# A change to a kernel

A Trainium2 kernel in Tile. Each change is traced through the code before it is run; then its result is given, and at the end why.

## The inputs

From the reference program:

~~~python
D_MODEL = 2048
BATCH = 1
SEQ = 256
DEPTH = 1
DEC_BATCH = 8
DEC_SEQ = 8
PAST_LEN = 1024
PAGE_SIZE = 128
A_HEADS = 8
A_DK = 128
A_DV = 128
A_WIDTH = A_HEADS * A_DV
A_CHUNK = 64
B_HEADS = 8
Q_RANK = 512
KV_RANK = 512
NOPE_DIM = 128
ROPE_DIM = 64
V_DIM = 128
B_WIDTH = B_HEADS * V_DIM
ROPE_THETA = 10000.0
MLA_SCALE = (NOPE_DIM + ROPE_DIM) ** -0.5
Q_BLOCK = 128
D_FF = 4 * D_MODEL
EPS = 1e-6
IN_SIZES = (A_HEADS * A_DK, A_HEADS * A_DK, A_HEADS * A_DV, A_WIDTH, Q_RANK, KV_RANK, ROPE_DIM, D_MODEL, D_MODEL)
IN_COLS = 3 * A_HEADS * A_DK + A_WIDTH + Q_RANK + KV_RANK + ROPE_DIM + 2 * D_MODEL
kernel_name = "hgrn2_mla_gated_hybrid_step"
~~~

The reference program's inputs, by name, type and shape:

~~~text
x_prompt: float32 [1, 256, 2048]
x_sample: float32 [8, 8, 2048]
c_prompt: float32 [1, 2048]
c_sample: float32 [8, 2048]
cache_ckv: float32 [1, 80, 128, 512]
cache_kpe: float32 [1, 80, 128, 64]
state_hgrn: float32 [1, 8, 8, 128, 128]
page_table: int32 [8, 8]
w_ada: float32 [1, 2048, 12288]
b_ada: float32 [1, 12288]
g_pre_mix: float32 [1, 2048]
g_post_mix: float32 [1, 2048]
g_pre_mlp: float32 [1, 2048]
g_post_mlp: float32 [1, 2048]
w_in: float32 [1, 2048, 9280]
lb_logits: float32 [2, 1024]
g_hgrn_norm: float32 [1, 1024]
w_a_out: float32 [1, 1024, 2048]
g_q_norm: float32 [1, 512]
w_q_up: float32 [1, 512, 1536]
g_kv_norm: float32 [1, 512]
w_kv_up: float32 [1, 512, 2048]
w_b_out: float32 [1, 1024, 2048]
w_o: float32 [1, 2048, 2048]
w_up: float32 [1, 2048, 8192]
w_down: float32 [1, 8192, 2048]
~~~

## The kernel

This version passes the check below. Parts that the changes do not touch are left out, as marked.

~~~python
from contextlib import ExitStack
import concourse.bass as bass
import concourse.tile as tile
from concourse import mybir
from concourse._compat import with_exitstack
F32 = mybir.dt.float32
F32R = mybir.dt.float32r
I32 = mybir.dt.int32
U8 = mybir.dt.uint8
AF = mybir.ActivationFunctionType
ALU = mybir.AluOpType
AX = mybir.AxisListType
PSUM = bass.MemoryType.PSUM
DRAM = bass.MemoryType.DRAM
D = 2048
NP = 256
NB = 8
NT = 8
NS = NB * NT
N = NP + NS
P = 128
KF = D // P
NH = 8
DK = 128
RANK = 512
RF = RANK // P
ROPE = 64
DFF = 4 * D
EPS = 1e-6
SCALE = (128 + ROPE) ** -0.5
PAST = 1024
LEVELS = (32, 16, 8, 4, 2, 1)
C_ONES, C_ROT, C_FOLD = 0, 128, 256
C_COS, C_SIN, C_SCAN, C_CAUS = 320, 640, 960, 1280
C_NEW, C_VM, C_PEXP, C_PR, C_E9, C_END = 1408, 1920, 1924, 2052, 2053, 2062
def _consts():
# ... lines 37 to 48 left out
    pos = np.concatenate([np.arange(NP), np.tile(PAST + np.arange(NT), NB)]).astype(np.float32)
    ang = (pos[None, :] * inv[:, None]).astype(np.float32).astype(np.float64)
    c[:, C_COS:C_COS + N] = np.tile(np.cos(ang), (4, 1))
    c[:, C_SIN:C_SIN + N] = np.tile(np.sin(ang), (4, 1))
# ... lines 53 to 72 left out
    return c, masks, np.eye(P, dtype=np.float32)
# ... lines 74 to 83 left out
):
    nc = tc.nc
    dbg = dbg or {}
    def dump(name, ap):
        if name in dbg:
            nc.sync.dma_start(out=dbg[name], in_=ap)
    w_ada, w_in, w_a_out, w_q_up = w_ada[0], w_in[0], w_a_out[0], w_q_up[0]
    w_kv_up, w_b_out, w_o, w_up, w_down = w_kv_up[0], w_b_out[0], w_o[0], w_up[0], w_down[0]
    const = ctx.enter_context(tc.tile_pool(name="const", bufs=1))
    wraw = ctx.enter_context(tc.tile_pool(name="wraw", bufs=3))
    whl = ctx.enter_context(tc.tile_pool(name="whl", bufs=3))
    adap = ctx.enter_context(tc.tile_pool(name="adap", bufs=1))
    acc = ctx.enter_context(tc.tile_pool(name="acc", bufs=4, space=PSUM))
    aux = ctx.enter_context(tc.tile_pool(name="aux", bufs=4, space=PSUM))
    dram = ctx.enter_context(tc.tile_pool(name="dram", bufs=1, space=DRAM))
    cst = const.tile([P, C_END], F32, name="cst")
    ident = const.tile([P, P], F32, name="ident")
    lmask = const.tile([P, len(LEVELS), P], U8, name="lmask")
# ... lines 102 to 106 left out
    def bank(pool=None):
        if pool is acc:
            return acc.tile([P, 512], F32, name="acc")
        return aux.tile([P, 512], F32, name="aux")
    def log_exp_tables(after):
        with tc.issue_after(after.ins):
            nc.scalar.preload_act_table_set("natural_log_exp_and_others")
    def mm(out, lhsT, rhs, start, stop):
        nc.tensor.matmul(out, lhsT=lhsT, rhs=rhs, start=start, stop=stop)
    def transpose(out, in_, k):
        nc.tensor.transpose(out=out, in_=in_, identity=ident[:k, :k])
    def mul(out, a, b, eng=None):
        (eng or nc.vector).tensor_tensor(out=out, in0=a, in1=b, op=ALU.mult)
    def add(out, a, b, eng=None):
        (eng or nc.vector).tensor_tensor(out=out, in0=a, in1=b, op=ALU.add)
    def sub(out, a, b, eng=None):
        (eng or nc.vector).tensor_tensor(out=out, in0=a, in1=b, op=ALU.subtract)
    def split(hi, lo, src):
        nc.scalar.copy(out=hi, in_=src)
        sub(lo, src, hi.bitcast(F32))
    def bc(ap, shape):
        return ap.broadcast_to(shape)
    def load_w(w2d, k0, nk, c0, ncols):
        raw = wraw.tile([P, 2048], F32, name="raw")
        rv = raw[:, 0:nk * ncols].rearrange("p (k c) -> p k c", c=ncols)
        nc.sync.dma_start(
            out=rv, in_=w2d[k0 * P:(k0 + nk) * P, c0:c0 + ncols].rearrange("(k p) c -> p k c", p=P))
        return raw, rv
    def split_w(rv, k0, nk, ncols):
        hi = whl.tile([P, 1024], F32R, name="whi")
        lo = whl.tile([P, 1024], F32R, name="wlo")
        hv = hi[:, 0:nk * ncols].rearrange("p (k c) -> p k c", c=ncols)
        lv = lo[:, 0:nk * ncols].rearrange("p (k c) -> p k c", c=ncols)
        split(hv, lv, rv[:, k0:k0 + nk])
        return hv, lv
    def mm3(out, wh, wl, xh, xl, start, stop):
        mm(out, wh, xh, start, False)
        mm(out, wh, xl, False, False)
        mm(out, wl, xh, False, stop)
    side = {"work": None, "per": 0}
    def advance(n):
        for _ in range(n):
            if side["work"] is not None and next(side["work"], 1) == 1:
                side["work"] = None
    def finish_side():
        while side["work"] is not None:
            advance(1)
    hook = {"every": 0, "n": 0}
    def tick():
        if hook["every"]:
            hook["n"] += 1
            if hook["n"] % hook["every"] == 0:
                next(ada_steps, None)
        advance(side["per"])
    def gemm(w2d, kt0, nkt, c0, xh, xl):
        ps = [bank(acc), bank(acc)]
        for r0 in range(0, nkt, 8):
            raw, rv = load_w(w2d, kt0 + r0, 8, c0, 256)
            for s in range(2):
                hv, lv = split_w(rv, 4 * s, 4, 256)
                for k in range(4):
                    kk = r0 + 4 * s + k
                    for m in range(2):
                        ms = slice(m * P, (m + 1) * P)
                        mm3(ps[m][:, 0:N], hv[:, k, ms], lv[:, k, ms], xh[:, kk], xl[:, kk],
                            kk == 0, kk == nkt - 1)
            tick()
        return ps
    def rstd_of(x, tmp, r):
        nc.scalar.activation(out=tmp, in_=x, func=AF.Ln)
        nc.scalar.activation(out=r, in_=tmp, func=AF.Exp, scale=-0.5)
        mul(tmp, r, r)
        mul(tmp, tmp, x)
        nc.vector.tensor_scalar(out=tmp, in0=tmp, scalar1=-0.5, scalar2=1.5, op0=ALU.mult, op1=ALU.add)
        mul(r, r, tmp)
    def mean_eps(out, ps, n):
        nc.vector.tensor_scalar(out=out, in0=ps, scalar1=1.0 / n, scalar2=EPS, op0=ALU.mult, op1=ALU.add)
    mod = const.tile([P, 96, 9], F32, name="mod")
    vec = const.tile([P, 192], F32, name="vec")
    lbv = const.tile([P, 3, 8], F32, name="lbv")
    cT = const.tile([P, KF, 32], F32, name="cT")
    pidx = const.tile([P, NB], I32, name="pidx")
    V_GPM, V_GPO, V_GPL, V_GPD, V_LB, V_GH, V_GQ, V_GKV, V_BA = 0, 16, 32, 48, 64, 80, 88, 92, 96
    def pool(name, bufs=1, side="left"):
        return tc.tile_pool(name=name, bufs=bufs, side=side, reuse_waits="tile")
    pstack = ExitStack()
    ppool = pstack.enter_context(pool("ppool", 1, "right"))
    part = ppool.tile([P, 4, 2, N], F32, name="part")
    init = ExitStack()
    ip = init.enter_context(tc.tile_pool(name="init", bufs=1, side="right", reuse_waits="tile"))
    ca = ip.tile([P, 2, P], F32, name="ca")
    nc.sync.dma_start(out=ca[:, 0], in_=c_sample.rearrange("b (f c) -> (b f) c", c=P))
    nc.sync.dma_start(out=ca[0:KF, 1], in_=c_prompt.rearrange("o (f c) -> (o f) c", c=P))
    nc.sync.dma_start(out=ident, in_=eye)
    sc_ = ip.tile([P, 2, P], F32, name="sc_")
    nc.vector.memset(cT, 0.0)
    ps = bank()
    for i, n in ((0, P), (1, KF)):
        nc.scalar.activation(out=sc_[0:n, i], in_=ca[0:n, i], func=AF.Sigmoid)
        mul(sc_[0:n, i], sc_[0:n, i], ca[0:n, i])
        transpose(ps[:, i * P:i * P + n], sc_[0:n, i], n)
    nc.vector.tensor_copy(out=cT[:, :, 0:1], in_=ps[:, P:P + KF].rearrange("p (f o) -> p f o", o=1))
    nc.vector.tensor_copy(out=cT[:, :, 1:9], in_=ps[:, 0:P].rearrange("p (b f) -> p f b", f=KF))
    def vcol(base, f):
        return vec[:, base + f:base + f + 1]
    def ada_gen():
        for cc in (4, 0, 5, 1, 6, 2, 7, 3) + tuple(range(8, 24)):
            ps = bank()
            for r0 in range(0, KF, 4):
                raw, rv = load_w(w_ada, r0, 4, cc * 512, 512)
                for k in range(4):
                    mm(ps[32 * k:32 * (k + 1)], cT[:, r0 + k], rv[:, k], r0 == 0, r0 == KF - 4)
                if r0 == KF - 4:
                    row = adap.tile([P, 512], F32, name="adarow")
                    nc.scalar.copy(out=row, in_=ps)
                    p2 = bank()
                    for j in range(4):
                        mm(p2[:, j * 9:(j + 1) * 9], row[:, j * P:(j + 1) * P], cst[:, C_E9:C_E9 + 9], True, True)
                    add(mod[:, 4 * cc:4 * cc + 4], p2[:, 0:36].rearrange("p (j c) -> p j c", c=9),
                        bc(vec[:, V_BA + 4 * cc:V_BA + 4 * cc + 4, None], [P, 4, 9]))
                yield
    ada_steps = ada_gen()
    for _ in range(3):
        next(ada_steps)
    nc.scalar.dma_start(out=cst, in_=consts)
    vrow = ip.tile([96, P], F32, name="vrow")
    brow = ip.tile([96, P], F32, name="brow")
    for src, r0, n in ((g_pre_mix, V_GPM, 16), (g_post_mix, V_GPO, 16), (g_pre_mlp, V_GPL, 16),
                       (g_post_mlp, V_GPD, 16), (lb_logits, V_LB, 16), (g_hgrn_norm, V_GH, 8),
                       (g_q_norm, V_GQ, 4), (g_kv_norm, V_GKV, 4)):
        nc.scalar.dma_start(out=vrow[r0:r0 + n], in_=src.rearrange("o (r c) -> (o r) c", c=P))
    nc.scalar.dma_start(out=brow, in_=b_ada.rearrange("o (r c) -> (o r) c", c=P))
    ptab = ip.tile([8, NB], I32, name="ptab")
    nc.scalar.dma_start(out=ptab, in_=page_table.rearrange("b g -> g b"))
    ps = bank()
    transpose(ps[:, 0:96], vrow, 96)
    transpose(ps[:, 96:192], brow, 96)
    nc.scalar.copy(out=vec, in_=ps[:, 0:192])
    def late_init():
        mraw = ip.tile([P, len(LEVELS), P], F32, name="mraw")
        nc.scalar.dma_start(out=mraw, in_=masks)
        nc.vector.tensor_copy(out=lmask, in_=mraw)
        l0, l1 = vec[:, V_LB:V_LB + 8], vec[:, V_LB + 8:V_LB + 16]
        lm = ip.tile([P, 3, 8], F32, name="lm")
        nc.vector.tensor_tensor(out=lm[:, 2], in0=l0, in1=l1, op=ALU.max)
        sub(lm[:, 0], l0, lm[:, 2])
        sub(lm[:, 1], l1, lm[:, 2])
        nc.scalar.activation(out=lm[:, 0:2], in_=lm[:, 0:2], func=AF.Exp)
        add(lm[:, 2], lm[:, 0], lm[:, 1])
        nc.vector.reciprocal(out=lm[:, 2], in_=lm[:, 2])
        mul(lbv[:, 0], lm[:, 0], lm[:, 2])
        nc.vector.tensor_scalar(out=lbv[:, 1], in0=lbv[:, 0], scalar1=-1.0, scalar2=1.0, op0=ALU.mult, op1=ALU.add)
        ptf = ip.tile([8, NB], F32, name="ptf")
        nc.vector.tensor_copy(out=ptf, in_=ptab)
        ps = bank()
        mm(ps[:, 0:NB], cst[0:8, C_PEXP:C_PEXP + P], ptf, True, True)
        pif = ip.tile([P, NB], F32, name="pif")
        nc.vector.tensor_scalar(out=pif, in0=ps[:, 0:NB], scalar1=16.0, scalar2=cst[:, C_PR:C_PR + 1],
                                op0=ALU.mult, op1=ALU.add)
        nc.vector.tensor_copy(out=pidx, in_=pif)
    def mod_gain(m0, g0, plus_one, f0=0, nf=KF):
        v = mod[:, m0 + f0:m0 + f0 + nf]
        if plus_one:
            nc.vector.tensor_scalar(out=v, in0=v, scalar1=1.0, scalar2=None, op0=ALU.add)
        mul(v, v, bc(vec[:, g0 + f0:g0 + f0 + nf, None], [P, nf, 9]))
    def smp(t):
        return t[:, :, NP:N].rearrange("p f (b t) -> p f b t", t=NT)
    def mods(m0, f0, nf):
        return bc(mod[:, m0 + f0:m0 + f0 + nf, 1:9, None], [P, nf, NB, NT])
    SH1, SC1, GT1, SH2, SC2, GT2 = 0, 16, 32, 48, 64, 80
    oA = dram.tile([P, NH, N], F32, name="oA")
    oB = dram.tile([P, NH, N], F32, name="oB")
    hstack = ExitStack()
    hpool = hstack.enter_context(pool("hpool"))
    hh = hpool.tile([P, KF, N], F32R, name="hh")
    hl = hpool.tile([P, KF, N], F32R, name="hl")
    kstack = ExitStack()
    keep = kstack.enter_context(pool("keep"))
    ckvT = keep.tile([P, RF, N], F32, name="ckvT")
    kpeT = keep.tile([P, N], F32, name="kpeT")
    ckvs = keep.tile([NS, RANK], F32, name="ckvs")
    xsm = x_sample.rearrange("b t d -> (b t) d")
    TOK = ((0, 0, P), (1, P, P), (2, NP, NS))
    qst_stack = ExitStack()
    mq = qst_stack.enter_context(pool("mq"))
    qst = mq.tile([P, 6, NB, NS], F32, name="qst")
    lrstack = ExitStack()
    lr = lrstack.enter_context(pool("lr"))
    kvd = ckvT
    qn = lr.tile([P, RF, N], F32, name="qn")
    qd = qn
    kr = lr.tile([P, N], F32, name="kr")
    def partial(q, cols, outs):
        raw = wraw.tile([P, 2048], F32, name="raw")
        rv = raw.rearrange("p (k c) -> p k c", c=512)
        rows = w_in[q * 512:(q + 1) * 512]
        if cols[1] == cols[0] + 256:
            nc.sync.dma_start(out=rv, in_=rows[:, cols[0]:cols[0] + 512].rearrange("(k p) c -> p k c", p=P))
        else:
            for i, c0 in enumerate(cols):
                nc.sync.dma_start(out=rv[:, :, 256 * i:256 * (i + 1)],
                                  in_=rows[:, c0:c0 + 256].rearrange("(k p) c -> p k c", p=P))
        ps = [bank(acc) for _ in range(4)]
        for s in range(2):
            hv, lv = split_w(rv, 2 * s, 2, 512)
            for k in range(2):
                kk = 4 * q + 2 * s + k
                for m in range(4):
                    ms = slice(m * P, (m + 1) * P)
                    mm3(ps[m][:, 0:N], hv[:, k, ms], lv[:, k, ms], hh[:, kk], hl[:, kk],
                        kk % 4 == 0, kk % 4 == 3)
        for m in range(4):
            if q == 0:
                nc.scalar.copy(out=outs[m], in_=ps[m][:, 0:N])
            else:
                add(outs[m], outs[m], ps[m][:, 0:N])
    def partial_kpe(q):
        raw, rv = load_w(w_in, 4 * q, 4, 5120, 64)
        hi = whl.tile([P, 1024], F32R, name="whi")
        lo = whl.tile([P, 1024], F32R, name="wlo")
        hv = hi[:, 0:512].rearrange("p (k o c) -> p k o c", o=2, c=64)
        lv = lo[:, 0:512].rearrange("p (k o c) -> p k o c", o=2, c=64)
        split(hv, lv, bc(rv[:, :, None, :], [P, 4, 2, 64]))
        ps = bank(acc)
        for k in range(4):
            ks = slice(k * P, (k + 1) * P)
            mm3(ps[:, 0:N], hi[:, ks], lo[:, ks], hh[:, 4 * q + k], hl[:, 4 * q + k], k == 0, k == 3)
        if q == 0:
            nc.scalar.copy(out=kr, in_=ps[:, 0:N])
        else:
            add(kr, kr, ps[:, 0:N])
    def steps(q, n):
        if q < 3:
            for _ in range(n):
                next(ada_steps)
    with pool("xp") as xp:
        hraw = xp.tile([P, KF, N], F32, name="hraw")
        xt = [xp.tile([P, D], F32, name=f"xt{i}") for i in range(3)]
        junk = xp.tile([P, D], F32, name="junk")
        ssq = xp.tile([P, 3], F32, name="ssq")
        rr = xp.tile([P, 3], F32, name="rr")
        tt = xp.tile([P, 3], F32, name="tt")
        for i, t0, n in TOK:
            nc.sync.dma_start(out=xt[i][0:n], in_=x_prompt[0, t0:t0 + n] if i < 2 else xsm)
            if i == 0:
                next(ada_steps)
        nc.vector.memset(ssq, 1.0)
        for i, t0, n in TOK:
            sq_ = nc.scalar.activation(out=junk[0:n], in_=xt[i][0:n], func=AF.Square, accum_out=ssq[0:n, i:i + 1])
        log_exp_tables(sq_)
        mean_eps(ssq, ssq, D)
        rstd_of(ssq, tt, rr)
        for i, t0, n in TOK:
            nc.vector.tensor_scalar(out=xt[i][0:n], in0=xt[i][0:n], scalar1=rr[0:n, i:i + 1], scalar2=None,
                                    op0=ALU.mult)
        for f in range(KF):
            ps = bank()
            fs = slice(f * P, (f + 1) * P)
            for i, t0, n in TOK:
                transpose(ps[:, t0:t0 + n], xt[i][0:n, fs], n)
            nc.scalar.copy(out=hraw[:, f], in_=ps[:, 0:N])
            if f % 4 == 3:
                next(ada_steps)
        late_init()
        for q in range(4):
            f0 = 4 * q
            mod_gain(SC1, V_GPM, True, f0, 4)
            hs = hraw[:, f0:f0 + 4]
            mul(smp(hs), smp(hs), mods(SC1, f0, 4), nc.gpsimd)
            add(smp(hs), smp(hs), mods(SH1, f0, 4), nc.gpsimd)
            for f in range(f0, f0 + 4):
                nc.vector.tensor_scalar(out=hraw[:, f, 0:NP], in0=hraw[:, f, 0:NP], scalar1=mod[:, SC1 + f, 0:1],
                                        scalar2=mod[:, SH1 + f, 0:1], op0=ALU.mult, op1=ALU.add)
            split(hh[:, f0:f0 + 4], hl[:, f0:f0 + 4], hs)
            partial(q, (4608, 4864), [kvd[:, f] for f in range(4)])
            steps(q, 2)
            partial(q, (4096, 4352), [qd[:, f] for f in range(4)])
            steps(q, 2)
            partial_kpe(q)
            partial(q, (0, 1024), [part[:, 0, 0], part[:, 0, 1], part[:, 1, 0], part[:, 1, 1]])
            steps(q, 2)
            partial(q, (2048, 3072), [part[:, 2, 0], part[:, 2, 1], part[:, 3, 0], part[:, 3, 1]])
            steps(q, 2)
        dump("h", hraw)
    init.close()
    with pool("lr2", 2) as lr2:
        for t, g0, dst in ((kvd, V_GKV, ckvT), (qd, V_GQ, qn)):
            sq = lr2.tile([P, RF, N], F32, name="lrsq")
            mul(sq, t, t)
            ps = bank()
            for f in range(RF):
                mm(ps[:, 0:N], ones, sq[:, f], f == 0, f == RF - 1)
            xx = lr2.tile([P, N], F32, name="lrx")
            tm = lr2.tile([P, N], F32, name="lrm")
            r = lr2.tile([P, N], F32, name="lrr")
            mean_eps(xx, ps[:, 0:N], RANK)
            rstd_of(xx, tm, r)
            for f in range(RF):
                nc.vector.scalar_tensor_tensor(out=dst[:, f], in0=t[:, f], scalar=vcol(g0, f), in1=r,
                                               op0=ALU.mult, op1=ALU.mult)
        ps = bank()
        mm(ps[:, 0:N], rot, kr, True, True)
        k2 = lr2.tile([P, N], F32, name="k2")
        mul(k2, ps[:, 0:N], sin)
        mul(kpeT, kr, cos)
        add(kpeT, kpeT, k2)
        for i, t0, n in TOK:
            ps = bank()
            for f in range(RF):
                transpose(ps[0:n, f * P:(f + 1) * P], ckvT[:, f, t0:t0 + n], P)
            if i < 2:
                ct = lr2.tile([P, RANK], F32, name="ctok")
                nc.scalar.copy(out=ct, in_=ps)
                nc.scalar.dma_start(out=ckv_p[0, 0, t0:t0 + n], in_=ct)
            else:
                nc.scalar.copy(out=ckvs, in_=ps[0:NS])
                nc.scalar.dma_start(out=ckv_s[0].rearrange("b t c -> (b t) c"), in_=ckvs)
        ps = bank()
        for i, t0, n in TOK:
            transpose(ps[0:n, i * 64:(i + 1) * 64], kpeT[0:64, t0:t0 + n], 64)
        kt = lr2.tile([P, 3, 64], F32, name="ktok")
        nc.scalar.copy(out=kt[:, 0:2], in_=ps[:, 0:128].rearrange("p (i c) -> p i c", c=64))
        nc.scalar.copy(out=kt[0:NS, 2], in_=ps[0:NS, 128:192])
# ... lines 430 to 434 left out
    with pool("mp") as mp, pool("mp2", 2) as mp2:
        qh = mp.tile([P, RF, N], F32R, name="qh")
        ql = mp.tile([P, RF, N], F32R, name="ql")
        split(qh, ql, qn)
        ch = mp.tile([P, RF, NP], F32R, name="ch")
        cl = mp.tile([P, RF, NP], F32R, name="cl")
        split(ch, cl, ckvT[:, :, 0:NP])
        def mla_proj(i):
            raw = wraw.tile([P, 2048], F32, name="raw")
# ... lines 444 to 447 left out
            wt = mp2.tile([P, 2, RANK], F32, name="wt")
# ... lines 449 to 454 left out
            for s in range(2):
                hi = whl.tile([P, 1024], F32R, name="whi")
                lo = whl.tile([P, 1024], F32R, name="wlo")
# ... lines 458 to 467 left out
            qnt = mp2.tile([P, 2, N], F32, name="qnt")
            for m in range(2):
                nc.scalar.copy(out=qnt[:, m], in_=ps[m][:, 0:N])
            qr = mp2.tile([P, N], F32, name="qr")
            qp = mp2.tile([P, N], F32, name="qp")
            q2 = mp2.tile([P, N], F32, name="q2")
# ... lines 474 to 482 left out
            knT = mp2.tile([P, 2, NP], F32, name="knT")
# ... lines 484 to 496 left out
            vv = mp2.tile([P, 2, 2, P], F32, name="vv")
# ... lines 498 to 509 left out
        def prompt_scores(i, m, qnt, qp, knT):
            half = slice(m * 64, (m + 1) * 64)
            psc = bank()
            for o, t, s in ((0, 0, 0), (1, 1, 1), (2, 1, 0)):
                os_, ts_, ss = (slice(a * P, (a + 1) * P) for a in (o, t, s))
                mm(psc[:, os_], qnt[:, m, ts_], knT[:, m, ss], True, False)
                mm(psc[:, os_], qp[half, ts_], kpeT[half, ss], False, True)
            S = mp2.tile([P, 3, P], F32, name="Sp")
            add(S[:, 0:2], psc[:, 0:256].rearrange("p (o s) -> p o s", o=2),
                bc(cst[:, None, C_CAUS:C_CAUS + P], [P, 2, P]))
            nc.scalar.copy(out=S[:, 2], in_=psc[:, 256:384])
            mx = mp2.tile([P, 4], F32, name="mxp")
            nc.vector.tensor_reduce(out=mx[:, 0:1], in_=S[:, 0], axis=AX.X, op=ALU.max)
            nc.vector.tensor_reduce(out=mx[:, 1:2], in_=S[:, 1:3], axis=AX.XY, op=ALU.max)
            nc.vector.tensor_scalar(out=mx[:, 0:2], in0=mx[:, 0:2], scalar1=-SCALE, scalar2=None, op0=ALU.mult)
            nc.scalar.activation(out=S[:, 0], in_=S[:, 0], func=AF.Exp, scale=SCALE, bias=mx[:, 0:1],
                                 accum_out=mx[:, 2:3])
            nc.scalar.activation(out=S[:, 1:3], in_=S[:, 1:3], func=AF.Exp, scale=SCALE, bias=mx[:, 1:2],
                                 accum_out=mx[:, 3:4])
            nc.vector.reciprocal(out=mx[:, 2:4], in_=mx[:, 2:4])
            nc.vector.tensor_scalar(out=S[:, 0], in0=S[:, 0], scalar1=mx[:, 2:3], scalar2=None, op0=ALU.mult)
            nc.vector.tensor_scalar(out=S[:, 1:3], in0=S[:, 1:3], scalar1=mx[:, 3:4], scalar2=None, op0=ALU.mult)
            return S
        def prompt_values(i, m, S, vv):
            hd = 2 * i + m
            pt = bank()
            for o, d in ((0, 0), (2, 1), (1, 2)):
                transpose(pt[:, d * P:(d + 1) * P], S[:, o], P)
            PT = mp2.tile([P, 3, P], F32, name="PTp")
            nc.scalar.copy(out=PT, in_=pt[:, 0:384].rearrange("p (o s) -> p o s", o=3))
            po = bank()
            mm(po[:, 0:P], vv[:, 0, m], PT[:, 0], True, True)
            mm(po[:, P:NP], vv[:, 0, m], PT[:, 1], True, False)
            mm(po[:, P:NP], vv[:, 1, m], PT[:, 2], False, True)
            ob = mp2.tile([P, NP], F32, name="ob")
            nc.vector.tensor_copy(out=ob, in_=po[:, 0:NP])
            nc.scalar.dma_start(out=oB[:, hd, 0:NP], in_=ob)
        pend = None
        for i in range(NH // 2):
            qnt, qp, knT, vv = mla_proj(i)
            if pend:
                for m in range(2):
                    prompt_values(i - 1, m, pend[0][m], pend[1])
            pend = ([prompt_scores(i, m, qnt, qp, knT) for m in range(2)], vv)
        for m in range(2):
            prompt_values(NH // 2 - 1, m, pend[0][m], pend[1])
    lrstack.close()
    ostack = ExitStack()
    olp = ostack.enter_context(pool("olp"))
    olat = olp.tile([P, RF, NH, NS], F32, name="olat")
    ckv_rows = cache_ckv[0].rearrange("n (g j) c -> (n g) (j c)", j=8)
    kpe_rows = cache_kpe[0].rearrange("n (g j) c -> (n g) (j c)", j=8)
    with pool("sr", 3) as sr, pool("sc", 2) as sc, pool("s1") as s1:
        def cp(i, out, in_):
            if i % 2:
                nc.vector.tensor_copy(out=out, in_=in_)
            else:
                nc.scalar.copy(out=out, in_=in_)
        def fold(S, psc, cs, n, mask=None):
            S2 = s1.tile([NS, 512], F32, name="Ss2")
            nc.scalar.copy(out=S2[:, 0:n], in_=psc[64:P, 0:n])
            if mask is not None:
                add(S2[:, 0:n], S2[:, 0:n], mask)
            add(S[:, cs], psc[0:64, 0:n], S2[:, 0:n])
        def sample_scores(b):
            off = bass.IndirectOffsetOnAxis(ap=pidx[:, b:b + 1], axis=0)
            kraw = sc.tile([P, 8, 64], F32, name="kraw")
            nc.gpsimd.indirect_dma_start(out=kraw.rearrange("p j c -> p (j c)"), out_offset=None, in_=kpe_rows,
                                         in_offset=off)
            S = sc.tile([NS, PAST + NS], F32, name="Ss")
            craws = []
            for hf in range(2):
                if hf:
                    craw = wraw.tile([P, 2048], F32, name="raw").rearrange("p (j c) -> p j c", c=RANK)
                else:
                    craw = sr.tile([P, 4, RANK], F32, name="craw")
                craws.append(craw)
                nc.gpsimd.indirect_dma_start(out=craw.rearrange("p j c -> p (j c)"), out_offset=None,
                                             in_=ckv_rows, in_offset=off, element_offset=hf * 4 * RANK)
            for hf in range(2):
# ... lines 590 to 592 left out
                for f in range(RF):
# ... lines 594 to 596 left out
                    th = sc.tile([P, 512], F32, name="th", bufs=4)
# ... lines 598 to 606 left out
                kt = sc.tile([P, 2, P], F32, name="ktp")
# ... lines 608 to 618 left out
            mx = sc.tile([NS, 2], F32, name="mxs")
# ... lines 620 to 625 left out
        def sample_values(b, S, craws):
# ... lines 627 to 630 left out
            PT = sc.tile([P, 9, 64], F32, name="PTs")
# ... lines 632 to 634 left out
            for j in range(8):
                g = j % 2
                mm(po[64 * g:64 * (g + 1)], PT[:, j], craws[j // 4][:, j % 4], j < 2, j == 7)
            mm(po[0:64], PT[0:64, 8], ckvs, False, True)
            ot = s1.tile([P, RANK], F32, name="ot")
            nc.scalar.copy(out=ot, in_=po)
            pt = bank()
            for f in range(RF):
                mm(pt[:, f * 64:(f + 1) * 64], ot[:, f * P:(f + 1) * P], cst[:, C_FOLD:C_FOLD + 64], True, True)
            nc.vector.tensor_copy(out=olat[:, :, :, b * NT:(b + 1) * NT],
                                  in_=pt[:, 0:256].rearrange("p (f h t) -> p f h t", f=4, h=NH))
# ... lines 646 to 652 left out
        for i in range(NH // 2):
            raw = wraw.tile([P, 2048], F32, name="raw")
            rv = raw[:, 0:1024].rearrange("p (k h c) -> p k h c", k=4, h=2)
            for m in range(2):
                nc.sync.dma_start(out=rv[:, :, m], in_=w_kv_up[:, (2 * i + m) * 256 + P:(2 * i + m + 1) * 256].rearrange(
                    "(k p) c -> p k c", p=P))
            po = bank()
            for m in range(2):
                for f in range(RF):
                    mm(po[:, m * 64:(m + 1) * 64], rv[:, f, m], olat[:, f, 2 * i + m], f == 0, f == RF - 1)
            ob = s1.tile([P, 2, NS], F32, name="obs")
            nc.scalar.copy(out=ob, in_=po[:, 0:128].rearrange("p (h t) -> p h t", h=2))
            nc.scalar.dma_start(out=oB[:, 2 * i:2 * i + 2, NP:N], in_=ob)
    ostack.close()
    qst_stack.close()
    kstack.close()
    def sigmoid_to(out, in_):
        return nc.scalar.activation(out=out, in_=in_, func=AF.Sigmoid)
    def hg_proj(hp, two):
        t = {}
        for kind, nm in ((1, "fg"), (0, "qT"), (3, "sg"), (2, "vT")):
            if hp == 0:
                t[nm + "r"] = part[:, kind]
                t[nm] = two.tile([P, 2, N], F32, name=nm) if nm != "vT" else None
                continue
            d = two.tile([P, 2, N], F32, name=nm)
            ps = gemm(w_in, 0, KF, 1024 * kind + 256 * hp, hh, hl)
            for h in range(2):
                nc.scalar.copy(out=d[:, h], in_=ps[h][:, 0:N])
            t[nm] = t[nm + "r"] = d
        return t
    def hg_math(hp, tl, two, one):
        hA, hB = 2 * hp, 2 * hp + 1
        def t2():
            return [P, 2, N]
        def blocks(t, T, u):
            return t[:, :, 0:T].rearrange("p h (n u) -> p h n u", u=u)
        fg, qT, sg, vT = tl["fg"], tl["qT"], tl["sg"], tl["vTr"]
        kT = two.tile(t2(), F32, name="kT")
# ... lines 692 to 694 left out
        log_exp_tables(sig)
        mul(qT, tl["qTr"], kT, nc.gpsimd)
        for h in range(2):
            hd = 2 * hp + h
            nc.vector.tensor_scalar(out=fg[:, h], in0=fg[:, h], scalar1=lbv[:, 1, hd:hd + 1],
                                    scalar2=lbv[:, 0, hd:hd + 1], op0=ALU.mult, op1=ALU.add)
        nc.vector.tensor_scalar(out=kT, in0=fg, scalar1=-1.0, scalar2=1.0, op0=ALU.mult, op1=ALU.add)
        nc.vector.tensor_scalar(out=fg, in0=fg, scalar1=2.0 ** -63, scalar2=None, op0=ALU.max)
        nc.scalar.activation(out=fg, in_=fg, func=AF.Ln)
        bb = one.tile(t2(), F32, name="bb")
        for h in range(2):
            nc.vector.tensor_tensor_scan(out=bb[:, h], data0=scanm, data1=fg[:, h], initial=0.0,
                                         op0=ALU.mult, op1=ALU.add)
        S0 = []
        for h in range(2):
            s0 = two.tile([P, NB, DK], F32, name="S0")
            nc.scalar.dma_start(out=s0, in_=state_hgrn[0, :, 2 * hp + h].rearrange("b k v -> k b v"))
            S0.append(s0)
        nlev = len(LEVELS)
        Xs = {}
        def level_operand(n):
            m = LEVELS[n]
            T = N if 2 * m <= NT else NP
            X = one.tile(t2(), F32, name="X", bufs=3)
            bv, xv, kv, qv = (blocks(t, T, 2 * m) for t in (bb, X, kT, qT))
            ref = bc(bv[:, :, :, m - 1:m], [P, 2, T // (2 * m), m])
            sub(xv[:, :, :, 0:m], ref, bv[:, :, :, 0:m])
            sub(xv[:, :, :, m:2 * m], bv[:, :, :, m:2 * m], ref)
            nc.scalar.activation(out=X[:, :, 0:T], in_=X[:, :, 0:T], func=AF.Exp)
            mul(xv[:, :, :, 0:m], xv[:, :, :, 0:m], kv[:, :, :, 0:m], nc.gpsimd)
            mul(xv[:, :, :, m:2 * m], xv[:, :, :, m:2 * m], qv[:, :, :, m:2 * m], nc.gpsimd)
            Xs[n] = X
        level_operand(0)
        yield
        vtok = one.tile([P, 2, 2, DK], F32, name="vtok")
        vs = one.tile([NS, 2, DK], F32, name="vs")
        ps, ps2 = bank(), bank()
# ... lines 732 to 735 left out
        nc.scalar.copy(out=vtok, in_=ps.rearrange("p (h t v) -> p h t v", h=2, t=2))
        nc.scalar.copy(out=vs, in_=ps2[0:NS, 0:256].rearrange("p (h v) -> p h v", h=2))
        level_operand(1)
        yield
        A = one.tile([P, 4, P], F32, name="A")
        As = one.tile([NS, 2, NS], F32, name="As")
        pS = bank()
        ps = bank()
# ... lines 744 to 749 left out
        kt = one.tile(t2(), F32, name="kt")
        qt = one.tile(t2(), F32, name="qt")
        eP = one.tile([P, 2, 4], F32, name="eP")
        eS = one.tile([P, 2, NB], F32, name="eS")
        bP = bb[:, :, 0:NP].rearrange("p h (n u) -> p h n u", u=64)
        bS = bb[:, :, NP:N].rearrange("p h (n u) -> p h n u", u=NT)
        for n in range(nlev):
            X = Xs.pop(n)
# ... lines 758 to 786 left out
        ps = bank()
# ... lines 788 to 797 left out
        e23 = one.tile([P, 2], F32, name="e23")
        mul(e23, eP[:, :, 2], eP[:, :, 3])
        yield
        ktok = one.tile([P, 2, 2, DK], F32, name="ktok")
        ks = one.tile([NS, 2, DK], F32, name="ks")
        ps, ps2 = bank(), bank()
# ... lines 804 to 807 left out
        nc.scalar.copy(out=ktok, in_=ps.rearrange("p (h t v) -> p h t v", h=2, t=2))
        nc.scalar.copy(out=ks, in_=ps2[0:NS, 0:256].rearrange("p (h v) -> p h v", h=2))
        yield
        ps = bank()
# ... lines 812 to 814 left out
        S1 = one.tile([P, 2, DK], F32, name="S1")
        Sf = one.tile([P, 2, DK], F32, name="Sf")
        nc.scalar.copy(out=S1, in_=ps[:, 0:256].rearrange("p (h v) -> p h v", h=2))
# ... lines 818 to 822 left out
        o = one.tile(t2(), F32, name="o")
        sq = one.tile(t2(), F32, name="osq")
        for h in range(2):
# ... lines 826 to 834 left out
            vx = one.tile([NS, 4, DK], F32, name="vx")
            mul(vx, bc(vs[:, h, None, :], [NS, 4, DK]), bc(cst[0:NS, C_VM:C_VM + 4, None], [NS, 4, DK]), nc.gpsimd)
            yield
            Sn = one.tile([P, NB, DK], F32, name="Sn")
            pss = [bank(), bank()]
            for g in range(2):
                gs = slice(32 * g, 32 * (g + 1))
                mm(pss[g], ks[gs, h], vx[gs], True, True)
            for g in range(2):
                for b in range(4):
                    bb_ = 4 * g + b
                    nc.vector.scalar_tensor_tensor(out=Sn[:, bb_], in0=S0[h][:, bb_], scalar=eS[:, h, bb_:bb_ + 1],
                                                   in1=pss[g][:, b * P:(b + 1) * P], op0=ALU.mult, op1=ALU.add)
            nc.scalar.dma_start(out=s_s[0, :, hA + h].rearrange("b k v -> k b v"), in_=Sn)
        mul(sq, o, o, nc.gpsimd)
        yield
        xx = one.tile(t2(), F32, name="ox")
        r = one.tile(t2(), F32, name="or")
        for h in range(2):
            ps = bank()
            mm(ps[:, 0:N], ones, sq[:, h], True, True)
            mean_eps(xx[:, h], ps[:, 0:N], DK)
        rstd_of(xx, sq, r)
        for h in range(2):
            nc.vector.scalar_tensor_tensor(out=o[:, h], in0=o[:, h], scalar=vcol(V_GH, hA + h), in1=r[:, h],
                                           op0=ALU.mult, op1=ALU.mult)
        mul(o, o, sg, nc.gpsimd)
        nc.scalar.dma_start(out=oA[:, hA:hB + 1], in_=o)
    def gates(g):
        for c0, nm in ((7232, "gb"), (5184, "ga")):
            ps = gemm(w_in, 0, KF, c0 + 256 * g, hh, hl)
            s = gsp.tile([P, 2, N], F32, name=nm)
            for m in range(2):
                sigmoid_to(s[:, m], ps[m][:, 0:N])
            gate[(nm, g)] = s
    gate = {}
    hook["every"] = 1
    side["per"] = 2
    with pool("hg2", 2) as hg2, pool("hg1", 1) as hg1:
        for hp in range(NH // 2):
            tl = hg_proj(hp, hg2)
            finish_side()
            side["work"] = hg_math(hp, tl, hg2, hg1)
            advance(1)
            if hp == 0:
                pstack.close()
                gstack0 = ExitStack()
                gsp = gstack0.enter_context(pool("gsp", 3, "right"))
        hook["every"] = 2
        gates(0)
        gates(1)
        finish_side()
    mgstack = ExitStack()
    mg = mgstack.enter_context(pool("mg", 1, "right"))
    mh = mg.tile([P, KF, N], F32R, name="mh")
    ml = mg.tile([P, KF, N], F32R, name="ml")
    with pool("gt") as gt:
        ah = gt.tile([P, NH, N], F32R, name="ah")
        al = gt.tile([P, NH, N], F32R, name="al")
        bh = gt.tile([P, NH, N], F32R, name="bh")
        bl = gt.tile([P, NH, N], F32R, name="bl")
        for src, dh, dl in ((oB, bh, bl), (oA, ah, al)):
            for f0 in range(0, NH, 2):
                hr = gt.tile([P, 2, N], F32, name="hr")
                nc.scalar.dma_start(out=hr, in_=src[:, f0:f0 + 2])
                split(dh[:, f0:f0 + 2], dl[:, f0:f0 + 2], hr)
        gates(2)
        for g in range(8):
            for w, vh, vl, nm in ((w_b_out, bh, bl, "gb"), (w_a_out, ah, al, "ga")):
                ps = gemm(w, 0, 8, 256 * g, vh, vl)
                s = gate[(nm, g)]
                for m in range(2):
                    mul(s[:, m], s[:, m], ps[m][:, 0:N])
            s, s2 = gate.pop(("gb", g)), gate.pop(("ga", g))
            add(s, s, s2, nc.gpsimd)
            split(mh[:, 2 * g:2 * g + 2], ml[:, 2 * g:2 * g + 2], s)
            if g + 3 < 8:
                gates(g + 3)
    hook["every"] = 0
    hstack.close()
    mod_gain(GT1, V_GPO, False)
    mod_gain(SC2, V_GPL, True)
    fstack = ExitStack()
    xkeep = fstack.enter_context(pool("xkeep"))
    x1 = [xkeep.tile([P, D], F32, name=f"x1_{i}") for i in range(3)]
    def out_tile(pl, pl2, ps, f, m, m0, zt, ssum, first, banks):
        if first:
            nc.scalar.activation(out=ssum, in_=ps, func=AF.Square)
        else:
            t = pl2.tile([P, N], F32, name="sqt")
            nc.scalar.activation(out=t, in_=ps, func=AF.Square)
            add(ssum, ssum, t, nc.gpsimd)
        zg = pl2.tile([P, N], F32, name="zg")
        nc.scalar.activation(out=zg[:, 0:NP], in_=ps[:, 0:NP], func=AF.Copy, scale=mod[:, m0 + f, 0:1])
        mul(zg[:, NP:N].rearrange("p (b t) -> p b t", t=NT), ps[:, NP:N].rearrange("p (b t) -> p b t", t=NT),
            bc(mod[:, m0 + f, 1:9, None], [P, NB, NT]))
        for i, t0, n in TOK:
            dst = banks[0][:, m, i] if i < 2 else banks[1][0:NS, m]
            transpose(dst, zg[:, t0:t0 + n], P)
    def out_banks():
        return bank().rearrange("p (m i c) -> p m i c", m=2, i=2), \
            bank()[:, 0:256].rearrange("p (m c) -> p m c", m=2)
    def out_store(banks, zt, g):
        for m in range(2):
            fs = slice((2 * g + m) * P, (2 * g + m + 1) * P)
            nc.vector.tensor_copy(out=zt[0][:, fs], in_=banks[0][:, m, 0])
            last_ = nc.scalar.copy(out=zt[1][:, fs], in_=banks[0][:, m, 1])
        nc.vector.tensor_copy(out=zt[2][0:NS, 2 * g * P:(2 * g + 2) * P], in_=banks[1][0:NS].rearrange("p m c -> p (m c)"))
        return last_
    def tok_rstd(pl, ssum):
        ps = bank()
        for i, t0, n in TOK:
            mm(ps[0:n, i:i + 1], ssum[:, t0:t0 + n], ones[:, 0:1], True, True)
        xx = pl.tile([P, 3], F32, name="trx")
        tm = pl.tile([P, 3], F32, name="trt")
        r = pl.tile([P, 3], F32, name="trr")
        nc.vector.memset(xx, 1.0)
        mean_eps(xx[:, 0:2], ps[:, 0:2], D)
        mean_eps(xx[0:NS, 2:3], ps[0:NS, 2:3], D)
        rstd_of(xx, tm, r)
        return r
    with pool("zp") as zp, pool("zp2", 2) as zp2:
        zt = [zp.tile([P, D], F32, name=f"zt{i}") for i in range(3)]
        ssum = zp.tile([P, N], F32, name="ssum")
# ... lines 959 to 969 left out
        ssq2 = zp.tile([P, 3], F32, name="ssq2")
        r2 = zp.tile([P, 3], F32, name="r2")
        t2_ = zp.tile([P, 3], F32, name="t2_")
        junk = zp.tile([P, D], F32, name="junk2")
# ... lines 974 to 989 left out
        gh = gp.tile([P, KF, N], F32R, name="gh")
        gl = gp.tile([P, KF, N], F32R, name="gl")
        for q0 in range(0, KF, 4):
            t = zp2.tile([P, 4, N], F32, name="h2t")
# ... lines 994 to 1004 left out
    with pool("ml1") as ml1, pool("ml2", 2) as ml2:
        za = ml1.tile([P, KF, N], F32, name="za")
        ssum = ml1.tile([P, N], F32, name="ssum3")
        NCH = 8
        hook["every"] = 4
        for c in range(NCH):
            last = c == NCH - 1
            uh = ml2.tile([P, 8, N], F32R, name="uh")
            ul = ml2.tile([P, 8, N], F32R, name="ul")
            for g in range(4):
                ps = gemm(w_up, 0, KF, c * 1024 + 256 * g, gh, gl)
                for m in range(2):
                    u = ml2.tile([P, N], F32, name="u")
# ... lines 1018 to 1023 left out
            if last:
# ... lines 1025 to 1027 left out
                zt = [tp.tile([P, D], F32, name=f"zu{i}") for i in range(3)]
# ... lines 1029 to 1052 left out
_INS = ["x_prompt", "x_sample", "c_prompt", "c_sample", "cache_ckv", "cache_kpe", "state_hgrn", "page_table",
        "w_ada", "b_ada", "g_pre_mix", "g_post_mix", "g_pre_mlp", "g_post_mlp", "w_in", "lb_logits", "g_hgrn_norm",
        "w_a_out", "g_q_norm", "w_q_up", "g_kv_norm", "w_kv_up", "w_b_out", "w_o", "w_up", "w_down"]
_OUTS = [(1, 256, 2048), (8, 8, 2048), (1, 1, 256, 512), (1, 1, 256, 64), (1, 1, 8, 128, 128),
         (1, 8, 8, 512), (1, 8, 8, 64), (1, 8, 8, 128, 128)]
def kernel(**inputs):
# ... lines 1059 to 1067 left out
    for name, a in named:
        a = _np.ascontiguousarray(a)
        arrays[f"in_{name}_dram"] = a
        args.append(nc.dram_tensor(f"in_{name}_dram", a.shape, _mybir.dt.from_np(a.dtype), kind="ExternalInput").ap())
    for i, shape in enumerate(_OUTS):
        args.append(nc.dram_tensor(f"out_{i}_dram", shape, _mybir.dt.float32, kind="ExternalOutput").ap())
# ... lines 1074 to 1078 left out
~~~

## The check

Each version is built for the chip and then run in the instruction-level simulator with its race detector on. The run must end, and the outputs must be finite and agree with the reference within bounds. A version can fail by a data race, a semaphore race, a deadlock, NaN or inf, wrong values, a read of memory that it has not written, or a refusal by the build. The simulator fills memory that was never written with NaN and refuses most reads of bytes that still belong to an earlier tile. Tile gives a tile its slot at its first write; tiles of one tag take their slots in the order in which the code first writes them, while other ready work may be reordered; a deadlock over slots is found when the kernel is built.

## Change 1, to the kernel above

~~~diff
--- before.py
+++ after.py
@@ -126,8 +126,8 @@
         sub(lo, src, hi.bitcast(F32))
     def bc(ap, shape):
         return ap.broadcast_to(shape)
-    def load_w(w2d, k0, nk, c0, ncols):
-        raw = wraw.tile([P, 2048], F32, name="raw")
+    def load_w(w2d, k0, nk, c0, ncols, src=None):
+        raw = (src or wraw).tile([P, 2048], F32, name="raw")
         rv = raw[:, 0:nk * ncols].rearrange("p (k c) -> p k c", c=ncols)
         nc.sync.dma_start(
             out=rv, in_=w2d[k0 * P:(k0 + nk) * P, c0:c0 + ncols].rearrange("(k p) c -> p k c", p=P))
@@ -209,11 +209,12 @@
     nc.vector.tensor_copy(out=cT[:, :, 1:9], in_=ps[:, 0:P].rearrange("p (b f) -> p f b", f=KF))
     def vcol(base, f):
         return vec[:, base + f:base + f + 1]
+    araw = [wraw]
     def ada_gen():
         for cc in (4, 0, 5, 1, 6, 2, 7, 3) + tuple(range(8, 24)):
             ps = bank()
             for r0 in range(0, KF, 4):
-                raw, rv = load_w(w_ada, r0, 4, cc * 512, 512)
+                raw, rv = load_w(w_ada, r0, 4, cc * 512, 512, araw[0])
                 for k in range(4):
                     mm(ps[32 * k:32 * (k + 1)], cT[:, r0 + k], rv[:, k], r0 == 0, r0 == KF - 4)
                 if r0 == KF - 4:
@@ -276,6 +277,7 @@
     SH1, SC1, GT1, SH2, SC2, GT2 = 0, 16, 32, 48, 64, 80
     oA = dram.tile([P, NH, N], F32, name="oA")
     oB = dram.tile([P, NH, N], F32, name="oB")
+    part1 = dram.tile([P, 4, 2, N], F32, name="part1")
     hstack = ExitStack()
     hpool = hstack.enter_context(pool("hpool"))
     hh = hpool.tile([P, KF, N], F32R, name="hh")
@@ -339,20 +341,22 @@
         if q < 3:
             for _ in range(n):
                 next(ada_steps)
-    with pool("xp") as xp:
-        hraw = xp.tile([P, KF, N], F32, name="hraw")
-        xt = [xp.tile([P, D], F32, name=f"xt{i}") for i in range(3)]
-        junk = xp.tile([P, D], F32, name="junk")
-        ssq = xp.tile([P, 3], F32, name="ssq")
-        rr = xp.tile([P, 3], F32, name="rr")
-        tt = xp.tile([P, 3], F32, name="tt")
+    xstack = ExitStack()
+    xp = xstack.enter_context(pool("xp"))
+    hraw = xp.tile([P, KF, N], F32, name="hraw")
+    with pool("xq") as xq:
+        xt = [xq.tile([P, D], F32, name=f"xt{i}") for i in range(3)]
+        junk = hraw.rearrange("p f n -> p (f n)")
+        ssq = xq.tile([P, 3], F32, name="ssq")
+        rr = xq.tile([P, 3], F32, name="rr")
+        tt = xq.tile([P, 3], F32, name="tt")
         for i, t0, n in TOK:
             nc.sync.dma_start(out=xt[i][0:n], in_=x_prompt[0, t0:t0 + n] if i < 2 else xsm)
-            if i == 0:
-                next(ada_steps)
+        next(ada_steps)
         nc.vector.memset(ssq, 1.0)
         for i, t0, n in TOK:
-            sq_ = nc.scalar.activation(out=junk[0:n], in_=xt[i][0:n], func=AF.Square, accum_out=ssq[0:n, i:i + 1])
+            sq_ = nc.scalar.activation(out=junk[0:n, i * D // 2:i * D // 2 + D], in_=xt[i][0:n], func=AF.Square,
+                                       accum_out=ssq[0:n, i:i + 1])
         log_exp_tables(sq_)
         mean_eps(ssq, ssq, D)
         rstd_of(ssq, tt, rr)
@@ -368,26 +372,37 @@
             if f % 4 == 3:
                 next(ada_steps)
         late_init()
+    def modulate(q):
+        f0 = 4 * q
+        mod_gain(SC1, V_GPM, True, f0, 4)
+        hs = hraw[:, f0:f0 + 4]
+        mul(smp(hs), smp(hs), mods(SC1, f0, 4), nc.gpsimd)
+        add(smp(hs), smp(hs), mods(SH1, f0, 4), nc.gpsimd)
+        for f in range(f0, f0 + 4):
+            nc.vector.tensor_scalar(out=hraw[:, f, 0:NP], in0=hraw[:, f, 0:NP], scalar1=mod[:, SC1 + f, 0:1],
+                                    scalar2=mod[:, SH1 + f, 0:1], op0=ALU.mult, op1=ALU.add)
+        split(hh[:, f0:f0 + 4], hl[:, f0:f0 + 4], hs)
+    with pool("sraw", 3) as sraw, pool("p2", 1, "right") as p2:
+        partb = p2.tile([P, 4, 2, N], F32, name="partb")
+        araw[0] = sraw
+        modulate(0)
         for q in range(4):
-            f0 = 4 * q
-            mod_gain(SC1, V_GPM, True, f0, 4)
-            hs = hraw[:, f0:f0 + 4]
-            mul(smp(hs), smp(hs), mods(SC1, f0, 4), nc.gpsimd)
-            add(smp(hs), smp(hs), mods(SH1, f0, 4), nc.gpsimd)
-            for f in range(f0, f0 + 4):
-                nc.vector.tensor_scalar(out=hraw[:, f, 0:NP], in0=hraw[:, f, 0:NP], scalar1=mod[:, SC1 + f, 0:1],
-                                        scalar2=mod[:, SH1 + f, 0:1], op0=ALU.mult, op1=ALU.add)
-            split(hh[:, f0:f0 + 4], hl[:, f0:f0 + 4], hs)
             partial(q, (4608, 4864), [kvd[:, f] for f in range(4)])
             steps(q, 2)
             partial(q, (4096, 4352), [qd[:, f] for f in range(4)])
             steps(q, 2)
             partial_kpe(q)
-            partial(q, (0, 1024), [part[:, 0, 0], part[:, 0, 1], part[:, 1, 0], part[:, 1, 1]])
-            steps(q, 2)
-            partial(q, (2048, 3072), [part[:, 2, 0], part[:, 2, 1], part[:, 3, 0], part[:, 3, 1]])
-            steps(q, 2)
-        dump("h", hraw)
+            for kind in range(4):
+                if kind == 3 and q < 3:
+                    modulate(q + 1)
+                partial(q, (1024 * kind, 1024 * kind + 256),
+                        [pt_[:, kind, j] for pt_ in (part, partb) for j in range(2)])
+                if q == 3:
+                    nc.scalar.dma_start(out=part1[:, kind], in_=partb[:, kind])
+                steps(q, (2, 1, 1, 0)[kind])
+        araw[0] = wraw
+    dump("h", hraw)
+    xstack.close()
     init.close()
     with pool("lr2", 2) as lr2:
         for t, g0, dst in ((kvd, V_GKV, ckvT), (qd, V_GQ, qn)):
@@ -676,9 +691,12 @@
                 t[nm] = two.tile([P, 2, N], F32, name=nm) if nm != "vT" else None
                 continue
             d = two.tile([P, 2, N], F32, name=nm)
-            ps = gemm(w_in, 0, KF, 1024 * kind + 256 * hp, hh, hl)
-            for h in range(2):
-                nc.scalar.copy(out=d[:, h], in_=ps[h][:, 0:N])
+            if hp == 1:
+                nc.sync.dma_start(out=d, in_=part1[:, kind])
+            else:
+                ps = gemm(w_in, 0, KF, 1024 * kind + 256 * hp, hh, hl)
+                for h in range(2):
+                    nc.scalar.copy(out=d[:, h], in_=ps[h][:, 0:N])
             t[nm] = t[nm + "r"] = d
         return t
     def hg_math(hp, tl, two, one):
~~~

### Trace

1. The hunks in the diff's order.
   - `load_w` gains `src` and takes its `raw` tile from that pool or from `wraw`.
   - `araw` selects the pool for `ada_gen`.
   - `part1` is a new DRAM tile [P,4,2,N].
   - `xp` splits: `hraw` stays in `xp`; `xt`, `ssq`, `rr`, `tt` go to `xq`; `junk` becomes a view of `hraw`; one ada step moves behind the x loads.
   - The modulation becomes `modulate(q)`, called one block ahead. Pools `sraw` (3 slots, left) and `p2` (right, `partb`) open.
   - The two projection calls per q become four, one per kind, with 512 adjacent columns each. `partb` goes to `part1` at q == 3.
   - `hg_proj` at hp == 1 loads `part1[:, kind]` in place of `gemm`.

2. Is the `junk` view in range? `hraw` has 16·320 = 5120 columns. i=0 writes 0:2048, i=1 writes 1024:3072, i=2 writes 2048:4096. The overlaps are writes on ScalarE and are tracked on the `hraw` tile. The transposed copies into `hraw[:, f]` later replace every f over 0:320, with i=2 supplying columns 256:320. Nothing reads the junk values.

3. Is `mod` ready for each `modulate`? `ada_gen` takes four `next` calls per cc. Before the q loop there are 3 + 1 + 4 = 8, so cc 4 and 0 are done, giving mod 16:20 and 0:4. `modulate(0)` needs exactly those. In q=0 the steps are 2, 2, then 2, 1, 1 for kinds 0, 1, 2, which is 8 before `modulate(1)` at kind 3; cc 5 and 1 are done. q=1 finishes 6 and 2, and q=2 finishes 7 and 3. The count after the q loop is 32, as before the change.

4. Do column and head match? For kind 2 the call is (2048, 2304), so the single-DMA branch loads 2048:2560. Banks m=0,1 give heads 0,1 into `part[:, 2]`; m=2,3 give heads 2,3 into `partb[:, 2]`. The removed gemm at hp=1 used column 1024·kind+256, which is heads 2,3. q=0 copies and q=1..3 add, so every element of `partb` is written before it is added to. The `hh` blocks used are 4q..4q+3, and `modulate(q+1)` touches other blocks.

5. Is `part1` written before it is read? Four scalar-queue DMAs at q=3 write kinds 0..3. The hp=1 loads come much later on the sync queue. The Trainium skill's DMA page says a queue does not order a dependent DMA and that the completion semaphore is needed. `part1` is a pool tile, so its write-to-read dependency is tracked and receives that wait. Closed.

6. Does the space suffice with `sraw` and `p2` open? In bytes per partition: the printed const tiles are 8248+512+768+3456+768+96+2048+32 = 15928; wraw 24576; whl 24576; adap 2048. Right side: part 10240, init 6336, partb 10240. Left side: hh/hl 40960, keep 8448, qst 12288, lr 6400, hraw 20480, sraw 24576. The sum is 207096. The skill's SBUF page gives about 208 KiB usable, which leaves about 5,700. The close order is p2 before init on the right, and sraw, then xp, on the left.

7. Do slots stall? Each `partial` takes four `acc` banks and evacuates them. The ada `ps` remains in `aux` across steps, but neither `partial` nor `modulate` takes aux banks. Ada loads in `sraw` rotate over 3 slots, each read by its own four matmuls. In `hg2`, the hp=1 tiles take second slots, and `finish_side` traces the last uses of hp=0 before hp=2 needs a slot.

8. What else left with the gemms of hp == 1? `gemm` ends each r0 trip with `tick()`, which runs `next(ada_steps, None)` and `advance(side["per"])`. The side work is completed by `finish_side()` after `hg_proj`. The ada steps have no such completion, so the count must be made.

9. Count before the change, starting from 32 steps. With `hook["every"] = 1`, hp=1,2,3 run 4 gemms of 2 ticks each, giving 24 steps. With `every` = 2, `gates(0)` and `gates(1)` give 8 ticks and `gates(2)` gives 4. The g loop has two 8-row gemms per g, 16 ticks, and `gates(3..7)` adds 20. That is 48 ticks and 24 steps. The total is 48 steps, or 12 values of cc: 8..19. Then `hook["every"] = 0`.

10. What is needed there? `mod_gain(GT1, V_GPO, False)` reads mod 32:48, cc 8..11. `mod_gain(SC2, V_GPL, True)` reads mod 64:80, cc 16..19. The old count reached cc 19 exactly, with none to spare.

11. Count after the change. hp=1 does `nc.sync.dma_start(out=d, in_=part1[:, kind])` and ticks zero times. hp=2,3 give 16 steps. `hook["n"]` is 16 when `every` becomes 2, still even, so the later 48 ticks again give 24. The total is 40 steps, cc 8..17. cc 18 and 19, which write mod 72:80, have not been traced when `mod_gain(SC2, ...)` is. The diff adds no `next(ada_steps)` after the q loop.

12. Could something else have filled mod 72:80? `mod` is a const tile with no memset; its printed first writer is the `add(mod[:, 4 * cc:4 * cc + 4], ...)` in `ada_gen`. The bodies of `mla_proj`, `sample_scores` and `sample_values` are partly left out, as are a few other lines; no step is assumed there. The exact fit of the old count at 48 agrees with no further steps.

13. What does the read give? The `tensor_scalar` with `scalar1=1.0` and op add reads `mod[:, 64:80]`. Columns 72:80 still hold the simulator's NaN fill. They lie in the const pool, opened first and never closed, so no earlier tile owned them. The tile itself is partly written, so it has a slot and the build has no missing tile to refuse. NaN+1 is NaN, and so is its product with the gain. The later ada steps, under `hook["every"] = 4` in the MLP, trace cc 18 and 19 only after this read, so the write is ordered behind it.

14. GT1 is complete after 16 steps, so the mixer output scaling is unaffected. GT2, cc 20..23, now has 24 steps outstanding. The up gemms alone provide 64 ticks, and more ticks depend on unseen lines. That is a later concern.

15. Weighing: indices, space, slots and the DRAM round trip close. The missing eight ada steps are certain on every schedule, because the trace order itself puts the SC2 read before its writers. The expected result is NaN in the SC2 scale of feature blocks 8..15, found when it is read or propagated. A label of unwritten memory for the same event is the close alternative. Hidden ada steps in the omitted lines are the only way out.

Verdict before the run: it produces NaN or inf (chance of passing: 10 in 100).

### Result

The version read memory that it had not written, or went out of bounds.

~~~text
RuntimeError: Attempt to read data for sbuf tensor mod_78 (id: 9) accessed memory that's partially uninitialized
~~~

## Trying a fix

Steps 11 and 13 found this: `mod_78` is tile `mod` (78 is its name's suffix, not a column), read partially uninitialized. The hp=1 branch can supply the eight lost ticks; placed there, both ada steps and side work keep their old order.

~~~diff
--- before.py
+++ after.py
@@ -694,4 +694,6 @@
             if hp == 1:
                 nc.sync.dma_start(out=d, in_=part1[:, kind])
+                for _ in range(KF // 8):
+                    tick()
             else:
                 ps = gemm(w_in, 0, KF, 1024 * kind + 256 * hp, hh, hl)
~~~

Two ticks for each of four kinds restore eight steps, so 48 steps again reach cc 19 before `mod_gain(SC2, ...)`, and `hook["n"]` is 24, still even, when `every` becomes 2. GT2 keeps its old count too. Ada loads use `wraw` there, and aux banks are taken in the old order; no space is added. The remaining risk is a later fault that the uninitialized read hid, such as one in the MLP, whose lines the change leaves alone. Chance of passing: 90 in 100.

The patched version passed the check.

The pass bears out the eight lost steps and agrees with the count of 48. The message names `mod` but not the reading line; the count singles out the SC2 read. The patched version was not run on a chip. The patch cures the fault and keeps the `part1` load. The ada loads and matmuls stay in hp == 1, without the gemms beside them. Dropping `if q < 3:` in `steps` would also add eight, at q == 3, untested.

## Why change 1 failed

The rule comes from the message and the stated check: a VectorE read that touches unwritten SBUF bytes is refused. In the passing kernel the ticks of hp == 1 protected the SC2 read, with none to spare. A chip would be harmed too: by the code's order, the SC2 scale of feature blocks 8 to 15 would be computed from leftover SBUF contents, and the late ada steps would overwrite it unscaled.

The trace in hindsight. The cause was found, but the kind of failure forecast was not the one reported. Steps 9 to 11 decided it, and the recount agrees. Step 13 is false where it lets the read proceed: "NaN+1 is NaN, and so is its product with the gain". The simulator refused the read, so no NaN went on. Step 15 repeats this with "The expected result is NaN"; the outcome was the refusal it called the "close alternative". Step 12 rested partly on left-out lines; the result supports its reading that they supply no rescuing steps. The space, `part1` and slot doubts of steps 5 to 7 are settled for the check, since the patched version keeps that code and passes. Step 7 is wrong in details that change nothing here: hp == 0 makes no `vT` tile, so the `vT` tile of hp == 1 is the first of its tag and does not take a second slot; and hp == 0 already takes both `S0` slots, so the `S0` tiles of hp == 1 reuse them. Step 14's GT2 doubt was not reached in the failing version; the patched version restores the old count.

To carry over. When a change replaces calls that also advance a background generator, recount its steps up to each reader of what it writes. If a reader comes first and its SBUF bytes were never written, expect the simulator to refuse most such reads before any NaN spreads; if they hold an older value that the same tile wrote, expect that value to be read.
